# A change to a kernel

A Trainium2 kernel in raw Bass. Each change is traced through the code before it is run; then its result is given, and at the end why.

## The inputs

From the reference program:

~~~python
D_MODEL = 2048
BATCH = 1
SEQ = 128
DEPTH = 1
DEC_BATCH = 1
DEC_SEQ = 128
PAST_LEN = 128
GRID_W = 64
NORM_EPS = 1e-6
M_HEADS = 4
M_QK = 128
M_V = 256
M_CHUNK = 64
M_QK_W = M_HEADS * M_QK
M_V_W = M_HEADS * M_V
M_GATES = 4 * M_HEADS
A_HEADS = 16
A_KV = 4
A_GROUP = A_HEADS // A_KV
A_HD = 64
A_Q_W = A_HEADS * A_HD
A_KV_W = A_KV * A_HD
WINDOW = 128
ROPE_THETA = 10000.0
D_FF = 5632
N_MOD = 9
IN_SIZES = (M_QK_W, M_QK_W, M_V_W, M_V_W, M_GATES, A_Q_W, A_KV_W, A_KV_W, D_MODEL, D_MODEL)
IN_COLS = 2 * M_QK_W + 2 * M_V_W + M_GATES + A_Q_W + 2 * A_KV_W + 2 * D_MODEL
kernel_name = 'hybrid_mlstm_swa_flow_step'
~~~

The reference program's inputs, by name, type and shape:

~~~text
x_prompt: float32 [1, 128, 2048]
x_sample: float32 [1, 128, 2048]
cache_attn_k: float32 [1, 1, 128, 4, 64]
cache_attn_v: float32 [1, 1, 128, 4, 64]
state_mlstm_C: float32 [1, 1, 2, 4, 256, 128]
state_mlstm_n: float32 [1, 1, 2, 4, 128]
state_mlstm_m: float32 [1, 1, 2, 4]
c: float32 [1, 2048]
c_ctx: float32 [2048]
ada_w: float32 [1, 2048, 18432]
ada_b: float32 [1, 18432]
norm_ffn1_w: float32 [1, 2048]
ffn1_wi: float32 [1, 2048, 11264]
ffn1_wo: float32 [1, 5632, 2048]
norm_mix_w: float32 [1, 2048]
w_in: float32 [1, 2048, 8720]
mlstm_gate_b: float32 [1, 16]
mlstm_norm_w: float32 [1, 1024]
attn_q_norm_w: float32 [1, 64]
attn_k_norm_w: float32 [1, 64]
attn_sink: float32 [1, 16]
w_proj_m: float32 [1, 1024, 2048]
w_proj_a: float32 [1, 1024, 2048]
w_out: float32 [1, 2048, 2048]
norm_ffn2_w: float32 [1, 2048]
ffn2_wi: float32 [1, 2048, 11264]
ffn2_wo: float32 [1, 5632, 2048]
~~~

## The kernel

This version passes the check below. Parts that the changes do not touch are left out, as marked.

~~~python
from contextlib import ExitStack
import numpy as np
import concourse.bass as bass
from concourse import mybir
F32 = mybir.dt.float32
F32R = mybir.dt.float32r
ALU = mybir.AluOpType
ACT = mybir.ActivationFunctionType
AX = mybir.AxisListType
P = 128
D = 2048
KD = D // P
GROUPS = 2
CTX, LAT = 0, 1
TOK = GROUPS * P
CH = 512
NCH = D // CH
D_FF = 5632
FCH = D_FF // CH
MH, MQK, MV = 4, 128, 256
AH, AKV, HD = 16, 4, 64
NMOD = 9
EPS = 1e-6
GRID_W = 64
NEG = -3.0e38
# ... lines 26 to 34 left out
NG = 4 * MH
IN_GM = ZCH * CH + NG
U_F1 = 0
FFN_UNITS = 16 + (FCH - 1) * 24 + 8
U_IN = U_F1 + FFN_UNITS
# ... lines 40 to 46 left out
RAW, SPL = 4, 4
SH1, SC1, G1, SH2, SC2, G2, SH3, SC3, G3 = range(NMOD)
# ... lines 49 to 59 stand in the diff
    c = np.zeros((P, C_W), np.float32)
    s, t = np.arange(P)[:, None], np.arange(P)[None, :]
    c[:, C_ID:C_ID + P] = s == t
# ... lines 63 to 81 left out
        self.eng, self.sem, self.n = eng, sem, 0
    def __call__(self, *instructions):
        for ins in instructions:
# ... lines 85 to 87 left out
def build(nc, I, O):
    ctx = ExitStack()
    with ctx:
        def sem(name):
            return ctx.enter_context(nc.semaphore(name))
        def sems(name, n):
            return [sem(f"{name}{i}") for i in range(n)]
        BASE = (nc.sbuf_base + 63) // 64 * 64
        top = [BASE]
        def place(name, shape, dt=F32, at=None):
            if at is not None:
                top[0] = at
            size = 4 * int(np.prod(shape[1:]))
            t = nc.alloc_sbuf_tensor_at(name, shape, dt, offset=top[0])
            top[0] += (size + 31) // 32 * 32
            assert top[0] <= 229344, (name, top[0])
            return t
# ... lines 105 to 111 left out
        cst = place("cst", [P, C_W])
        adacols = place("adacols", [P, NMOD * KD, GROUPS])
        ctile = place("ctile", [P, KD, 32])
        normw = place("normw", [P, 3, KD])
        acol = place("acol", [P, KD, GROUPS])
# ... lines 117 to 123 stand in the diff
        acc = place("acc", [P, GROUPS, D])
        AFTER_ACC = top[0]
        ada_x = place("ada_x", [P, 2, 4, CH], at=SLOT)
# ... lines 127 to 132 left out
        Z = place("Z", [P, GROUPS, ZW], at=SLOT)
        SCR = top[0]
        ada_w_sb = place("ada_w_sb", [P, 4, 4, CH])
# ... lines 136 to 141 stand in the diff
        ada_bias = place("ada_bias", [P, 2, CH])
# ... lines 143 to 172 left out
        n0_rows = place("n0_rows", [2 * MH, P])
# ... lines 174 to 179 stand in the diff
        CT = place("CT", [P, 2 * MH, MV + 1], at=SCR + 16480)
        c_new = place("c_new", [P, 2, MH * 2, MQK], at=SCR + 16480)
        qkT = place("qkT", [P, 4, MH, P], at=SCR + 16480 + 8256)
# ... lines 183 to 189 left out
        kTz_lat = place("kTz_lat", [P, AKV, 2, 2 * P], at=SCR + 16480)
        qT = place("qT", [P, GROUPS, AH // 2, P], at=SCR + 16480 + 8256 + 2048)
        probT = place("probT", [P, 2, CH])
# ... lines 193 to 198 stand in the diff
        mix = place("mix", [P, GROUPS, D], at=SLOT + 16384)
        n_new = place("n_new", [2, MH * P], at=SCR + 16480 + 8256)
        ps = nc.alloc_psum_tensor("ps", [P, 8, CH], F32)
        gate_dram = nc.dram_tensor("gate_dram", (3, KD, GROUPS, P), F32).ap()
        ident = cst[:, C_ID:C_ID + P]
        raw_landed = sems("raw_landed", RAW)
        hi_ready, lo_ready, units_done = sem("hi_ready"), sem("lo_ready"), sem("units_done")
        cst_landed, rows_landed, x_landed = sem("cst_landed"), sem("rows_landed"), sem("x_landed")
# ... lines 207 to 213 stand in the diff
        gT_ps, gT_ready, ada_blk_ready, ada_T_done = sem("gT_ps"), sem("gT_ready"), sem("ada_blk_ready"), sem("ada_T_done")
        ctile_zeroed = sem("ctile_zeroed")
        bias_zeroed, xm_act, acol_ready = sem("bias_zeroed"), sem("xm_act"), sem("acol_ready")
# ... lines 217 to 219 left out
        norm_ps, xm_ready, xT_hi_ready, xT_lo_ready = sem("norm_ps"), sem("xm_ready"), sem("xT_hi_ready"), sem("xT_lo_ready")
# ... lines 221 to 259 left out
        def landed(c, q):
            if q > 1:
                return 16 * (c + 1)
            return 16 * (c + 1 - min(3, (c - 1) // 2 if c > 1 else 0)) if isinstance(c, int) else 16 * (c - 2)
# ... lines 264 to 269 left out
            def ada_load(n, tiles=range(4)):
                c = PRE_CHUNKS[n]
                if 0 in tiles:
                    at_least(sp, ada_rows_done, n - 1)
                    src = I["ada_b"][0:1, c * CH:(c + 1) * CH].broadcast_to([GROUPS, CH])
                    sp.dma_start(ada_bias[0:GROUPS, n % 2, :], src).then_inc(bias_landed[n % 2], 16)
                for q in tiles:
                    w = I["ada_w"][0].rearrange("(q k p) n -> q p k n", k=4, p=P)[q]
                    if n in (3, 5, 7) and q < 2:
                        at_least(sp, ada_used, 4 * n + q - 7 if n > 3 else 0)
                        sp.dma_start(ada_x[:, q, :, :], w[:, :, c * CH:(c + 1) * CH]).then_inc(ada_x_landed[q], 16)
                    else:
                        at_least(sp, ada_used, 4 * n + q - (7 if n in (4, 6, 8) and q < 2 else 3))
                        sp.dma_start(ada_w_sb[:, q, :, :], w[:, :, c * CH:(c + 1) * CH]).then_inc(ada_landed[q], 16)
# ... lines 284 to 354 left out
        def _(pool):
# ... lines 356 to 373 left out
            for d in range(2):
                pool.dma_start(m0_row[32 * d + MH:32 * d + 2 * MH, :],
                             I["state_mlstm_m"][0, 0, d].rearrange("(h a) -> h a", a=1)).then_inc(misc_landed, 16)
            def gate_load(r):
                for g in range(GROUPS):
                    row = gate_dram[r].rearrange("(a k) g p -> g a k p", a=1)[g]
                    pool.dma_start(gate_bc[:, g, :].rearrange("q (k p) -> q k p", p=P),
                                   row.broadcast_to([P, KD, P])).then_inc(gate_landed, 16)
            def gate_store(r, at):
                pool.dma_start(gate_dram[r].rearrange("k g p -> (k g) p"), gate_rows[:, at, :]).then_inc(gate_stored, 16)
# ... lines 384 to 386 left out
            pool.wait_ge(ada_used, 4 * (ADA_PRE + 2 * (FCH - 1)))
# ... lines 388 to 394 stand in the diff
            pool.dma_start(O["new_mlstm_m"][0, 0:1, 1, :], mt[0:1, 1, 0:MH]).then_inc(state_stored, 16)
# ... lines 396 to 405 left out
            chain = Chain(pool, pool_chain)
# ... lines 407 to 413 left out
            for h0, h1 in ((0, AH), (AH, HN)):
# ... lines 415 to 422 left out
                ins = pool.tensor_tensor(z, z, head_tmp[:, 0:n, :], ALU.add)
                if h0 == 0:
                    chain(ins)
            ins.then_inc(rope_done, 1)
# ... lines 427 to 430 left out
            pool.dma_start(m_normw[:], all_rows(I["mlstm_norm_w"], MH * MV)).then_inc(mnorm_landed, 16)
            pool.wait_ge(mnorm_landed, 16)
            for c in range(2):
                pool.wait_ge(z_copied, ZCH - 1 + c)
                zo = Z[:, :, ZO + c * CH:ZO + (c + 1) * CH]
                ins = pool.tensor_tensor(zo, zo, m_normw[:, c * CH:(c + 1) * CH].unsqueeze(1).to_broadcast([P, GROUPS, CH]), ALU.mult)
# ... lines 437 to 450 stand in the diff
        def _(pe):
            def ada_q(c, q):
# ... lines 453 to 457 left out
                else:
                    pe.wait_ge(ada_landed[q], landed(c, q))
# ... lines 460 to 463 left out
                mm.then_inc(ada_used, 1)
            def ada_acc(c):
                for q in range(4):
                    ada_q(c, q)
            def vec_direct(c):
                pe.wait_ge(ada_rows_done, c)
                pe.wait_ge(ada_landed[0], landed(c, 0))
# ... lines 471 to 487 stand in the diff
                for b in range(4):
                    mm = pe.matmul(ps[32 * b:32 * b + 32, 7, 0:P], cst[:, C_SEL:C_SEL + 32],
                                   ada_rows_sb[:, b * P:(b + 1) * P], start=True, stop=True)
                mm.then_inc(ada_sel_done, 1)
            def ada_T(c):
                pe.wait_ge(ada_blk_ready, c + 1)
                pe.transpose(ps[:, 7, P:2 * P], ada_rows_sb[:, 0:P], ident).then_inc(ada_T_done, 1)
# ... lines 495 to 532 left out
            def x_chunk(us, ux, banks, between=None, stage=None):
                for k in range(8):
                    if stage is not None:
                        pe.wait_ge(xT_lo_ready, 8 * stage + k + 1)
                        if k == 0:
                            pe.wait_ge(xm_act, 8 * stage + 1)
                    unit(us + k, ux, xT_hi, xT_lo, 2 * k, banks, k == 0, k == 7)
                    if between:
                        between(k)
# ... lines 542 to 546 left out
            def ffn(f, u0, stage):
# ... lines 548 to 671 left out
                if f == 0:
# ... lines 673 to 690 stand in the diff
                    gate_T((G3,))
                    step(FCH - 1)
                def end_between(n):
                    if n == 0:
# ... lines 695 to 702 stand in the diff
            ada_sel(0)
            ada_T(0)
# ... lines 705 to 710 left out
            pe.wait_ge(ada_cols_done, 2)
            norm0(range(7, 8))
# ... lines 713 to 730 stand in the diff
                    mm = pe.matmul(ps[0:2 * NG, 4, 0:TOK], wg[:, k, :, :].rearrange("p a n -> p (a n)"), xT[:, k, :],
                                   start=(k + half == 0), stop=(k == KD - 1 and half == 1))
# ... lines 733 to 748 left out
            def scan_T():
# ... lines 750 to 752 left out
                pe.transpose(ps[:, 4, 40:40 + 2 * MH], n0_rows[:], cst[0:2 * MH, C_ID:C_ID + 2 * MH]).then_inc(mT_ps, 1)
            def m_last():
                pe.wait_ge(m_ready, 1)
                for d in range(2):
                    last = (P - 1, 0)[d]
# ... lines 758 to 760 left out
            for v in range(16):
# ... lines 762 to 785 stand in the diff
                    m_last()
# ... lines 787 to 921 left out
            def mixed_T(j):
# ... lines 923 to 936 left out
                                          Z[:, g, o:o + P], ident)
# ... lines 938 to 944 stand in the diff
                    pe.wait_ge(z_copied, {8: 5, 16: 6, 32: 7}[b])
# ... lines 946 to 1007 left out
            for j in range(8):
# ... lines 1009 to 1011 left out
                if j == 4:
                    pe.wait_ge(gm_used, NCH)
                if j == 6:
                    pe.wait_ge(mix_ready, NCH)
# ... lines 1016 to 1020 left out
            for n in range(NCH):
                if n >= 2:
                    pe.wait_ge(x_updated, NCH + n - 1)
                for k in range(8 if n < NCH - 1 else 4):
# ... lines 1025 to 1030 stand in the diff
                if g == CTX:
# ... lines 1032 to 1035 left out
        def _(act):
            chain = Chain(act, act_chain)
            def split(us, ux):
                if isinstance(ux, int) and us + ux >= U_END:
                    return
                slot = (us // 2) % RAW
                if us % 2 == 0:
                    act.wait_ge(raw_landed[slot], 16 * (us // 2 // RAW + 1) + ux * 2)
# ... lines 1044 to 1052 stand in the diff
                    w = I["ada_w"][0].rearrange("(q k p) n -> q p k n", k=4, p=P)[q]
                    if macs is None:
                        at_least(act, ada_used, 4 * c + q - 3)
# ... lines 1056 to 1061 stand in the diff
                if before:
# ... lines 1063 to 1071 left out
            def norm0_quarter(q):
# ... lines 1073 to 1079 left out
                for b in range(2):
                    for g in range(GROUPS):
                        k = 4 * q + 2 + b
                        ins = act.activation(xm[:, k, g * P:(g + 1) * P], xm[:, k, g * P:(g + 1) * P], ACT.Identity,
                                             scale=acol[:, k, g:g + 1], bias=adacols[:, SH1 * KD + k, g:g + 1])
# ... lines 1085 to 1122 left out
            def ffn(f, u0):
# ... lines 1124 to 1130 left out
                def ffn_in(i, us, ux, ada=None, last=False, g3=None):
                    first = isinstance(i, int) and i == 0
                    for k in range(16):
                        if not isinstance(i, int) or k or i:
                            split(us + k + AHEAD, ux)
# ... lines 1136 to 1143 stand in the diff
                            ada_load(ada + 2, 0, (1,), (i - 2) * VEC1 + 8)
# ... lines 1145 to 1149 left out
                def step(i, ux, last=False, g3=None):
                    ffn_in(i, u0 + 16, ux, 2 * i + ADA_PRE - 2 if f == 0 else None, last, g3)
                    for k in range(8):
# ... lines 1153 to 1159 stand in the diff
                                ada_load(2 * i + ADA_PRE, 0, (3,))
# ... lines 1161 to 1219 left out
            act.dma_start(cst[:], I["consts"]).then_inc(cst_landed, 16)
            for n, name in enumerate(("c_ctx", "c", "norm_ffn1_w", "norm_mix_w", "norm_ffn2_w")):
# ... lines 1222 to 1227 stand in the diff
            act.wait_ge(ctile_zeroed, 1)
            act.activation(ctile[:, :, 0:GROUPS].rearrange("p k g -> p g k"),
# ... lines 1230 to 1249 left out
            def evict(n):
                c, banks = Z_ORDER[n], (0, 2, 0, 2, 6, 6, 6, 4, 6)[n]
                act.wait_ge(units_done, U_IN + 8 * n + 8)
# ... lines 1253 to 1260 left out
                act.activation(dst, src, ACT.Sigmoid if c in (4, 5) else ACT.Copy).then_inc(z_copied, 1)
# ... lines 1262 to 1269 stand in the diff
                    act.activation(den[:], exp_negm[:], ACT.Ln, bias=1.0).then_inc(softplus_ready, 1)
                if v == 28:
                    act.wait_ge(mt_ready, 1)
                    act.activation(exp_negm[:], mt[:].rearrange("p d c -> p (d c)"), ACT.Exp, scale=-1.0).then_inc(exps_ready, 1)
# ... lines 1274 to 1279 left out
            def decays_of(i):
# ... lines 1281 to 1283 left out
                for hd in range(MH):
                    ins = act.activation(decays[:, i % 2, hd, :], ps[:, 4 + i % 2, hd * P:(hd + 1) * P], ACT.Exp,
                                         bias=apad[:, d, g * MH + hd:g * MH + hd + 1], scale=-1.0)
# ... lines 1287 to 1293 left out
            def exps(i):
# ... lines 1295 to 1297 left out
                for c in range(heads):
                    col = 4 * i + c if i < 4 else AH + 2 * (i - 4) + c
                    ins = act.activation(prob[:, i % 2, c * keys:(c + 1) * keys], ps[:, i % 2, c * keys:(c + 1) * keys],
                                         ACT.Exp, bias=neg_max[:, col:col + 1], accum_out=row_sum[:, col:col + 1])
                ins.then_inc(prob_ready, 1)
# ... lines 1303 to 1305 left out
            def mixed_hi(j):
# ... lines 1307 to 1314 stand in the diff
                        act.copy(qkT[:, n, :, :].rearrange("p h t -> p (h t)"), ps[:, n, :]).then_inc(qkT_copied_act, 1)
# ... lines 1316 to 1364 left out
            def blocks_hi(hi, src_ps, done):
                for j in range(8):
                    act.wait_ge(src_ps, j + 1)
                    act.copy(hi[:, 2 * j:2 * j + 2, :].rearrange("p a t -> p (a t)"), ps[:, j, :]).then_inc(done, 1)
# ... lines 1369 to 1374 stand in the diff
                        act.activation(sgm[:], ps[:, 0:2, :], ACT.Sigmoid).then_inc(sgm_ready, 1)
# ... lines 1376 to 1382 stand in the diff
                split(U_OUT + k + AHEAD, 0)
                if k % 8 == 4 and k > 8:
                    n = k // 8 - 1
                    act.wait_ge(x_updated, NCH + n + 1)
# ... lines 1387 to 1397 left out
        def _(dve):
            chain = Chain(dve, dve_chain)
            def split(us, ux):
                if isinstance(ux, int) and us + ux >= U_END:
                    return
                slot, half = (us // 2) % RAW, us % 2
# ... lines 1404 to 1406 left out
            def ada_rows(c, par, uses):
                dve.wait_ge(ada_used, 4 * c + 4)
                dve.wait_ge(bias_landed[par], uses)
                at_least(dve, ada_T_done, c)
                dve.tensor_tensor(ada_rows_sb[:], ps[:, 6, :], ada_bias[:, par, :], ALU.add).then_inc(ada_rows_done, 1)
# ... lines 1412 to 1415 left out
            def ada_blk(c):
                dve.wait_ge(ada_sel_done, c + 1)
                dve.tensor_copy(ada_rows_sb[:, 0:P], ps[:, 7, 0:P]).then_inc(ada_blk_ready, 1)
            def ada_cols(c):
                dve.wait_ge(ada_T_done, c + 1)
# ... lines 1421 to 1426 stand in the diff
                    acol[:], adacols[:, sc * KD:(sc + 1) * KD, :], 1.0,
                    normw[:, s, :].unsqueeze(2).to_broadcast([P, KD, GROUPS]), ALU.add, ALU.mult).then_inc(acol_ready, 1)
            def variance(s, g, squares):
                dve.wait_ge(sumsq_ready, 2 * NCH * s + squares)
                chain(dve.tensor_reduce(small[:, 8 + g:9 + g], small[:, 4 * g:4 * g + NCH], AX.X, ALU.add))
                dve.tensor_scalar(small[:, 10 + g:11 + g], small[:, 8 + g:9 + g], 1.0 / D, EPS, ALU.mult, ALU.add).then_inc(var_ready, 1)
# ... lines 1433 to 1494 left out
            def ffn(f, u0):
# ... lines 1496 to 1500 left out
                def hT_lo_last():
                    for a in range(2):
                        dve.wait_ge(hT_hi_ready, (FCH + 1) * f + FCH + a)
# ... lines 1504 to 1523 stand in the diff
                        if k or not first:
# ... lines 1525 to 1527 left out
                        if ada is not None:
                            if k == 0:
                                ada_blk(ada - 1)
                            if k == 4:
                                ada_cols(ada - 1)
                                ada_rows(ada, 0, 8 * ada + 16)
                            if k == 8:
# ... lines 1535 to 1541 stand in the diff
                            if not first:
                                dve.wait_ge(hT_ps, FCH * f + i)
                            dve.tensor_tensor(h[:], sg[:], ps[:, 2:4, :], ALU.mult).then_inc(h_done, 1)
                def ffn_out(j, us, ux, ada=None, g3=None):
                    for k in range(8):
                        split(us + k + AHEAD, ux)
                        if ada is not None:
# ... lines 1549 to 1551 left out
                            if k == 6:
                                ada_rows(ada + 1, 1, 8 * ada + 16)
# ... lines 1554 to 1566 stand in the diff
                            banks = 4 if n % 2 == 0 else 2
                            dve.wait_ge(units_done, us + ux + k + 1)
                            dve.wait_ge(acc_done, 45 * f + 4 * j + n + 1)
                            dve.tensor_tensor(acc[:, :, c], acc[:, :, c], ps[:, banks:banks + 2, :], ALU.add).then_inc(acc_done, 1)
                def ffn_end(us):
                    done = 45 * f + 4 * (FCH - 1) + 1
# ... lines 1573 to 1583 left out
                    def third(g):
                        c = cols[2]
                        ins = dve.tensor_tensor(acc[:, g, c], acc[:, g, c], ps[:, 4 + g, :], ALU.add)
# ... lines 1587 to 1674 left out
                if f == 0:
                    with dve.Fori(2, FCH) as i:
# ... lines 1677 to 1683 stand in the diff
                    step(FCH - 1)
                ffn_end(u0 + 16 + 24 * (FCH - 1))
            dve.memset(ada_bias[:], 0.0).then_inc(bias_zeroed, 1)
            dve.memset(ctile[:], 0.0).then_inc(ctile_zeroed, 1)
            dve.wait_ge(ctile_zeroed, 1)
            dve.memset(ctile[:, 0, 16:17], 1.0).then_inc(one_ready, 1)
# ... lines 1690 to 1692 left out
            for t in scan:
                ins = dve.memset(t[:], NEG)
# ... lines 1695 to 1701 stand in the diff
            for g in range(GROUPS):
                variance(0, g, 2 * NCH)
# ... lines 1704 to 1734 left out
            def log_forget():
                dve.wait_ge(softplus_ready, 1)
                den_v = den[:].rearrange("p (d g h) -> p d g h", d=2, g=GROUPS)
                for d in range(2):
                    ins = dve.scalar_tensor_tensor(by_dgh(lf[:])[:, d], f_pre[:, d], 0.0, den_v[:, d], ALU.min, ALU.subtract)
                ins.then_inc(lf_ready, 1)
            def gate_sums():
# ... lines 1742 to 1744 left out
                for d in range(2):
                    ins = dve.tensor_tensor(by_dgh(apad[:, :, 0:GROUPS * MH])[:, d], i_pre[:, d], b_v[:, d], ALU.subtract)
# ... lines 1747 to 1755 left out
            def maxima_cols():
# ... lines 1757 to 1759 left out
                dve.tensor_tensor(mt[:], bcol[:], mcol[:], ALU.add).then_inc(mt_ready, 1)
            def key_weights():
                dve.wait_ge(m_last_ps, 1)
# ... lines 1763 to 1771 stand in the diff
                if v == 17:
# ... lines 1773 to 1781 left out
                if v == 27:
# ... lines 1783 to 1794 stand in the diff
                chain(dve.tensor_reduce(stat[:, 0, HN * g + h0:HN * g + h0 + n], head_tmp[:, 0:n, :], AX.X, ALU.add))
# ... lines 1796 to 1857 left out
            def normalised(g):
# ... lines 1859 to 1862 left out
                dve.tensor_tensor(Z[:, g, ZAQ:ZAK].rearrange("p (h d) -> p h d", d=HD),
                                  ps[:, 4:6, :].rearrange("p a (h d) -> p (a h) d", d=HD),
                                  stat[:, 2, 0:AH].unsqueeze(2).to_broadcast([P, AH, HD]), ALU.mult).then_inc(ha_ready, 1)
# ... lines 1866 to 1871 left out
            for b in range(64):
# ... lines 1873 to 1876 left out
                if b == 46:
# ... lines 1878 to 1884 stand in the diff
                        dve.wait_ge(qkT_ps, n + 1)
# ... lines 1886 to 1970 left out
                if b == 63:
# ... lines 1972 to 1975 left out
                    dve.tensor_tensor(mix[:, :, 0:CH], sgm[:], sga0, ALU.add).then_inc(mix_ready, 1)
            def blocks_lo(lo, hi, hi_done, done):
                for j in range(8):
                    dve.wait_ge(hi_done, j + 1)
                    dve.tensor_tensor(lo[:, 2 * j:2 * j + 2, :].rearrange("p a t -> p (a t)"), ps[:, j, :],
                                      hi[:, 2 * j:2 * j + 2, :].bitcast(F32).rearrange("p a t -> p (a t)"),
                                      ALU.subtract).then_inc(done, 1)
# ... lines 1983 to 1988 stand in the diff
                        dve.tensor_tensor(sgm[:], sgm[:], ps[:, 4:6, :], ALU.mult).then_inc(gm_used, 1)
                    if k == 23:
                        dve.wait_ge(units_done, U_MERGE + 24 + ux)
                        dve.wait_ge(sga_ready, n + 1)
# ... lines 1993 to 2004 stand in the diff
# ... lines 2005 to 2008 left out
                dve.tensor_tensor(x[:, :, c], x[:, :, c], y_tmp[:], ALU.add).then_inc(x_updated, 1)
            dve.wait_ge(ctx_done, 3)
            chain(dve.tensor_tensor(y_tmp[:, CTX, :], ps[:, 2, :], gate_bc[:, CTX, c], ALU.mult))
            dve.tensor_tensor(x[:, CTX, c], x[:, CTX, c], y_tmp[:, CTX, :], ALU.add).then_inc(x_ctx, 1)
# ... lines 2013 to 2028 left out
def kernel(**inputs):
# ... lines 2030 to 2032 left out
    arrays, I, O = {}, {}, {}
# ... lines 2034 to 2036 left out
        I[name] = nc.dram_tensor(f"in_{name}", a.shape, F32, kind="ExternalInput").ap()
    for name, shape in OUTPUTS:
        O[name] = nc.dram_tensor(f"out_{name}", shape, F32, kind="ExternalOutput").ap()
# ... lines 2040 to 2042 left out
~~~

## The check

Each version is built for the chip and then run in the instruction-level simulator with its race detector on. The run must end, and the outputs must be finite and agree with the reference within bounds. A version can fail by a data race, a semaphore race, a deadlock, NaN or inf, wrong values, a read of memory that it has not written, or a refusal by the build. The simulator fills memory that was never written with NaN and refuses most reads of bytes that still belong to an earlier tile. The race detector takes semaphore waits and drains, with what follows from them, as order. Queue order serves between TensorE's matmuls and transposes, except in the row-tile case below; on another engine it does not order a compute instruction's write after an earlier compute instruction's read, whatever the distance. It also counts as data races, when nothing orders them, two engines on one PSUM bank and 32-partition quadrant, reads included; two matmuls from different row tiles of one tiling mode into one bank and quadrant; and two Pool instructions in which different Q7 cores both read or both write the same 16 partitions, the cores being counted from each operand's start partition. A wait on an engine's compute instruction covers its earlier compute instructions. Most reads of SBUF or PSUM bytes last written under another tensor's name are refused, padding included.

## Change 1, to the kernel above

~~~diff
--- before.py
+++ after.py
@@ -49,11 +49,22 @@
 ADA_PRE = 8
 PRE_CHUNKS = [v * 4 + q for q in range(4) for v in (SC1, SH1)] + [4 * G1]
 QT = 6
-VEC1, VEC2 = 20, 28
+VCH = 4 * SC3
+VEC1, VEC = 20, 2 * KD
+VEC_Z = (FCH - 2) * VEC1
+VEC_M = VEC_Z + VEC
+VEC_F2 = VEC_M + 3 * VEC
 MACS1 = {8: (0,), 9: (1, 2), 10: (3, 4), 11: (5, 6), 12: (7, 8), 13: (9, 10), 14: (11, 12), 16: (13, 14), 17: (15,), 18: (16, 17), 19: (18,), 20: (19,)}
-MACS2 = {6: (0,), 7: (1,), 8: (2,), 9: (3,), 10: (4,), 11: (5,), 12: (6,), 13: (7,), 14: (8,), 16: (9,), 18: (10,), 20: (11,), 22: (12, 13),
-         25: (14,), 26: (15,), 27: (16,), 28: (17,), 29: (18,), 30: (19,), 31: (20,), 32: (21,), 33: (22,), 34: (23,), 35: (24,),
-         36: (25,), 37: (26,), 38: (27,)}
+def macs_at(*counts):
+    table, n = {}, 0
+    for slot, many in counts:
+        table[slot] = tuple(range(n, n + many))
+        n += many
+    assert n == VEC
+    return table
+MACS_Z = macs_at(*((v, 2 if v % 2 == 0 else 1) for v in range(2, 23)), (23, 0))
+MACS_M = macs_at(*((v, 2 if v in (1, 3, 4, 6, 8, 9, 11, 13, 14, 16) else 1) for v in range(19)), (20, 1), (21, 1), (22, 1))
+MACS2 = macs_at(*((v, 1) for v in range(6, 15)), (16, 1), (18, 1), (20, 1), (22, 2), *((v, 1) for v in range(25, 33)), *((v, 2) for v in range(33, 37)), (37, 1), (38, 1))
 C_ID, C_TRI, C_MASK, C_COS, C_SIN, C_SEL, C_TWO = 0, 128, 384, 640, 704, 768, 800
 C_W = 816
 def shape_constants():
@@ -117,7 +128,7 @@
         small = place("small", [P, 64])
         gates = place("gates", [P, GROUPS, NG])
         ROWS = top[0]
-        colrows = place("colrows", [80, P])
+        colrows = place("colrows", [112, P])
         diag = place("diag", [P, GROUPS, P], at=ROWS)
         gate_rows = place("gate_rows", [2 * KD, 2, P], at=ROWS)
         SLOT = top[0]
@@ -136,6 +147,7 @@
         AFTER_ADA = top[0]
         vec_acc = place("vec_acc", [P, GROUPS, CH], at=SLOT + 32768)
         assert top[0] <= SCR
+        ada_m = [place("ada_m0", [P, 4, CH], at=SLOT + 8192)]
         gate_bc = place("gate_bc", [P, GROUPS, D], at=SCR + 16384)
         y_tmp = place("y_tmp", [P, GROUPS, CH], at=SCR + 32768 + 4096)
         top[0] = AFTER_ADA
@@ -174,6 +186,7 @@
         stat = place("stat", [P, 3, 2 * (AH + AKV)])
         row_sum = place("row_sum", [P, 2 * AH])
         neg_max = place("neg_max", [P, 2 * AH])
+        biascol = place("biascol", [P, 2 * KD])
         hstat = small[:, 16:48].rearrange("p (a c) -> p a c", a=4)
         num = place("num", [P, NC, MV + 1], at=SCR)
         c_raw = place("c_raw", [P, 2 * MH * 2, MQK], at=SCR)
@@ -193,6 +206,8 @@
         assert top[0] <= END
         hcT_hi = place("hcT_hi", [P, KD, TOK], F32R, at=SCR + (W_AT - SCR) % 256)
         hcT_lo = place("hcT_lo", [P, KD, TOK], F32R)
+        ada_m.append(place("ada_m1", [P, 4, CH]))
+        vec_m = [vec_acc, place("vec_m1", [P, GROUPS, CH]), place("vec_m2", [P, GROUPS, CH])]
         sgm = place("sgm", [P, GROUPS, CH], at=SLOT)
         sga = place("sga", [P, GROUPS, CH])
         sga0 = Z[:, LAT, 0:GROUPS * CH].rearrange("p (g c) -> p g c", g=GROUPS)
@@ -207,7 +222,8 @@
         cols_ps, cond_silu, zeroed = sem("cols_ps"), sem("cond_silu"), sem("zeroed")
         ada_landed, bias_landed = sems("ada_landed", 4), sems("bias_landed", 2)
         ada_x_landed = sems("ada_x_landed", 2)
-        one_ready, mac_done = sem("one_ready"), sem("mac_done")
+        one_ready, mac_done, ada_summed = sem("one_ready"), sem("mac_done"), sem("ada_summed")
+        ada_m_landed = sems("ada_m_landed", 2)
         ada_used, ada_rows_done = sem("ada_used"), sem("ada_rows_done")
         ada_sel_done, ada_cols_done = sem("ada_sel_done"), sem("ada_cols_done")
         sumsq_ready, var_ready, root_ready, diag_ready = sem("sumsq_ready"), sem("var_ready"), sem("root_ready"), sem("diag_ready")
@@ -388,7 +404,8 @@
             gate_load(0)
             pool.wait_ge(gate_rows_ready, FCH - 1)
             gate_store(1, 0)
-            pool.wait_ge(ada_used, 4 * 4 * G3)
+            pool.wait_ge(mac_done, VEC_M)
+            pool.wait_ge(ada_used, 4 * VCH)
             pool.dma_start(c_raw[:], I["state_mlstm_C"][0, 0].rearrange("d h (a p) k -> p (d h a) k", p=P)).then_inc(c_landed, 16)
             pool.wait_ge(mt_ready, 1)
             pool.dma_start(O["new_mlstm_m"][0, 0:1, 0, :], mt[P - 1:P, 0, 0:MH]).then_inc(state_stored, 16)
@@ -437,14 +454,13 @@
             ins.then_inc(zo_ready, 1)
             pool.wait_ge(mix_ready, NCH)
             pool.memset(acc[:], 0.0).then_inc(acc_done, 1)
-            pool.memset(ada_bias[:], 0.0).then_inc(bias_zeroed, 1)
             pool.wait_ge(units_done, U_OUT)
             pool.wait_ge(gate_stored, 32)
             gate_load(1)
             pool.wait_ge(gate_rows_ready, FCH)
             gate_store(2, 0)
             pool.wait_ge(gate_stored, 48)
-            pool.wait_ge(ada_used, 4 * NMOD * NCH)
+            pool.wait_ge(mac_done, VEC_F2 + 4 * VEC)
             pool.wait_ge(x_updated, 2 * NCH)
             gate_load(2)
         @blk.tensor
@@ -471,17 +487,24 @@
                 for j in range(4):
                     mm = pe.matmul(ps[32 * j:32 * j + 32, 6, :], ctile[:, j, :], ada_w_sb[:, 0, j, :], start=True, stop=False)
                 mm.then_inc(ada_used, 1)
-            def vec_sum(c, done, first):
-                if first:
-                    pe.wait_ge(ada_rows_done, c)
+            def vec_sum(c, done):
                 pe.wait_ge(ada_landed[3], landed(c, 3))
                 pe.wait_ge(mac_done, done)
                 flat = ctile[:].rearrange("p k c -> p (k c)")
                 for j in range(2):
-                    pe.matmul(ps[32 * j:32 * j + 32, 6, :], flat[:, 16 - j:48 - j], vec_acc[:, j, :], start=first, stop=True)
+                    pe.matmul(ps[32 * j:32 * j + 32, 6, :], flat[:, 16 - j:48 - j], vec_acc[:, j, :], start=False, stop=True)
                 for j in range(2, 4):
-                    mm = pe.matmul(ps[32 * j:32 * j + 32, 6, :], ctile[:, 12 + j, :], ada_w_sb[:, 3, j, :], start=first, stop=True)
-                mm.then_inc(ada_used, 4 if first else 3)
+                    mm = pe.matmul(ps[32 * j:32 * j + 32, 6, :], ctile[:, 12 + j, :], ada_w_sb[:, 3, j, :], start=False, stop=True)
+                mm.then_inc(ada_used, 3)
+            def column_sums(c, accs, done):
+                pe.wait_ge(ada_cols_done, c)
+                pe.wait_ge(mac_done, done)
+                for n, vec in enumerate(accs):
+                    for b in range(4):
+                        for g in range(GROUPS):
+                            at = 8 * n + 2 * b + g
+                            mm = pe.matmul(ps[:, 6, at:at + 1], vec[:, g, b * P:(b + 1) * P], ctile[:, 0, 16:17], start=True, stop=True)
+                mm.then_inc(ada_summed, len(accs))
             def ada_sel(c):
                 pe.wait_ge(ada_rows_done, c + 1)
                 at_least(pe, ada_cols_done, c)
@@ -673,18 +696,13 @@
                     with pe.Fori(2, FCH) as i:
                         def between(n):
                             if n == 2:
-                                vec_sum(2 * i + ADA_PRE - 1, (i - 1) * VEC1, False)
+                                vec_sum(2 * i + ADA_PRE - 1, (i - 1) * VEC1)
                         step(i, between, 2 * i + ADA_PRE - 2)
                 else:
                     with pe.Fori(1, 5) as t:
-                        c = t + 4 * G3 - 1
                         def between(n):
                             if n == 0:
-                                vec_sum(c, t * VEC2 + (FCH - 2) * VEC1, True)
-                            if n == 1:
-                                ada_sel(c)
-                            if n == 2:
-                                ada_T(c)
+                                column_sums(t + 4 * G3 - 1, [vec_acc], t * VEC + VEC_F2)
                         step(2 * t)
                         step(2 * t + 1, between)
                     pe.wait_ge(ada_cols_done, 4 * NMOD)
@@ -695,8 +713,8 @@
                         ada_T(ADA_PRE + 2 * (FCH - 1) - 1)
                 ffn_out(FCH - 1, u0 + 16 + 24 * (FCH - 1), 0, True, end_between if f == 0 else None)
             pe.wait_ge(cst_landed, 16)
-            pe.wait_ge(rows_landed, 80)
-            pe.transpose(ps[:, 0, 0:80], colrows[:, :], cst[0:80, C_ID:C_ID + 80]).then_inc(cols_ps, 1)
+            pe.wait_ge(rows_landed, 96)
+            pe.transpose(ps[:, 0, 0:112], colrows[:, :], cst[0:112, C_ID:C_ID + 112]).then_inc(cols_ps, 1)
             pe.wait_ge(cond_silu, 1)
             pe.wait_ge(one_ready, 1)
             ada_acc(0)
@@ -713,18 +731,7 @@
             ffn(0, U_F1, 0)
             norm(1)
             for m in range(2):
-                def between(k):
-                    a = 4 * SC3 + m
-                    if k == 3:
-                        if m == 0:
-                            pe.wait_ge(xm_ready, 12)
-                            pe.wait_ge(xm_act, 12)
-                        ada_acc(a)
-                    if k == 5:
-                        ada_sel(a)
-                    if k == 6:
-                        ada_T(a)
-                x_chunk(U_IN + 8 * m, 0, 2 * m, between, 1 if m == 0 else None)
+                x_chunk(U_IN + 8 * m, 0, 2 * m, None, 1 if m == 0 else None)
             pe.wait_ge(wg_ready, 1)
             for k in range(KD):
                 for half, xT in enumerate((xT_hi, xT_lo)):
@@ -762,24 +769,19 @@
                 if v % 8 == 0:
                     pe.wait_ge(z_copied, v // 8 + 1)
                 unit(U_IN + 16 + v, 0, xT_hi, xT_lo, 2 * (v % 8), 2 * (v // 8), v % 8 == 0, v % 8 == 7)
-                a = 4 * SC3 + 2 + v // 8
                 if v == 0:
                     gate_values()
                 if v == 1:
-                    pe.wait_ge(ada_cols_done, 4 * SC3 + 2)
+                    pe.wait_ge(ada_cols_done, VCH)
                     gate_T((G2,))
-                if v in (3, 11):
-                    ada_acc(a)
                 if v == 4:
                     gate_sums()
                 if v == 5:
                     pe.wait_ge(gate_rows_ready, FCH - 1)
-                if v in (5, 13):
-                    ada_sel(a)
-                if v in (6, 14):
-                    ada_T(a)
                 if v == 7:
                     gate_rows_T()
+                if v == 8:
+                    column_sums(VCH, [vec_acc], VEC_M)
                 if v == 10:
                     scan_T()
                 if v == 12:
@@ -938,7 +940,7 @@
                 mm.then_inc(hcT_ps, 1)
             qk_T(0)
             qk_T(1)
-            pe.wait_ge(ada_cols_done, 4 * G3)
+            pe.wait_ge(ada_cols_done, VCH + 1)
             for b in range(64):
                 k = b % 8
                 if b in (8, 16, 32):
@@ -1025,6 +1027,8 @@
                     if n == 0:
                         pe.wait_ge(mixT_lo_ready, min(k + 2, 8))
                     unit(U_OUT + 8 * n + k, 0, xT_hi, xT_lo, 2 * k, 2 * (n % 2), k == 0, k == 7)
+                    if n == 1 and k == 1:
+                        column_sums(VCH + 1, vec_m, VEC_F2)
             for g in range(GROUPS):
                 for k in range(4, 8):
                     mm = unit(U_OUT + 24 + k, 0, xT_hi, xT_lo, 2 * k, 2, False, k == 7, groups=(g,))
@@ -1044,9 +1048,9 @@
                 at_least(act, units_done, us + ux - SPL + 1)
                 half = us % 2
                 act.copy(w_hi[:, us % SPL, :, :], raw_w[:, slot, 2 * half:2 * half + 2, :]).then_inc(hi_ready, 1)
-            def ada_load(c, par, tiles=range(4), macs=None):
+            def ada_load(c, par, tiles=range(4), macs=None, bias=True):
                 src = I["ada_b"][0:1, bass.ds(c * CH, CH)].broadcast_to([GROUPS, CH])
-                if 0 in tiles:
+                if bias and 0 in tiles:
                     at_least(act, ada_rows_done, c - 1)
                     act.dma_start(ada_bias[0:GROUPS, par, :], src).then_inc(bias_landed[par], 16)
                 for q in tiles:
@@ -1056,6 +1060,11 @@
                     else:
                         act.wait_ge(mac_done, macs)
                     act.dma_start(ada_w_sb[:, q, :, :], w[:, :, bass.ds(c * CH, CH)]).then_inc(ada_landed[q], 16)
+            def ada_vec(c, tiles, landed, quarters, done):
+                act.wait_ge(mac_done, done)
+                for q in quarters:
+                    w = I["ada_w"][0].rearrange("(q k p) n -> q p k n", k=4, p=P)[q]
+                    act.dma_start(tiles[q], w[:, :, bass.ds(c * CH, CH)]).then_inc(landed[q], 16)
             squares = []
             def sumsq(s, n, g):
                 before = [i for i, (t, h) in enumerate(squares) if h == g]
@@ -1136,8 +1145,7 @@
                         if not first and k == (2 if isinstance(i, int) and i == 1 else 0):
                             hT_hi_of(i - 1)
                         if g3 is not None and k == 0:
-                            act.wait_ge(bias_zeroed, 2)
-                            ada_load(g3, 0)
+                            ada_vec(g3, [ada_w_sb[:, q, :, :] for q in range(4)], ada_landed, range(4), (g3 - 4 * G3) * VEC + VEC_F2)
                         if ada is not None and k == 4:
                             ada_load(ada + 1, 1, (1, 2, 0, 3))
                         if ada is not None and k == 13:
@@ -1153,7 +1161,7 @@
                         split(u0 + 32 + k + AHEAD, ux)
                         if f == 0:
                             if k == 0:
-                                ada_load(2 * i + ADA_PRE, 0, (0,))
+                                ada_load(2 * i + ADA_PRE, 0, (0,), bias=not last)
                             if k == 3 and not last:
                                 ada_load(2 * i + ADA_PRE, 0, (2,), (i - 2) * VEC1 + 16)
                             if k == 6 and not last:
@@ -1222,6 +1230,7 @@
                 src = I[name].rearrange("(k p) -> k p", p=P) if len(I[name].shape) == 1 else \
                     I[name].rearrange("a (k p) -> (a k) p", p=P)
                 act.dma_start(colrows[16 * n:16 * n + 16, :], src).then_inc(rows_landed, 16)
+            act.dma_start(colrows[80:112, :], I["ada_b"][0:1, VCH * CH:].rearrange("a (k p) -> (a k) p", p=P)).then_inc(rows_landed, 16)
             act.dma_start(x[:, CTX, :], I["x_prompt"][0]).then_inc(x_landed, 16)
             act.dma_start(x[:, LAT, :], I["x_sample"][0]).then_inc(x_landed, 16)
             act.wait_ge(cols_ps, 1)
@@ -1262,8 +1271,6 @@
             for v in range(32):
                 if v:
                     split(U_IN + v + AHEAD, 0)
-                if v in (4, 12, 20):
-                    ada_load(4 * SC3 + 1 + v // 8, 1 - v // 8 % 2)
                 if v == 18:
                     act.wait_ge(absf_ready, 1)
                     chain(act.activation(exp_negm[:], absf[:], ACT.Exp, scale=-1.0))
@@ -1307,8 +1314,11 @@
                 act.wait_ge(hcT_ps, j + 1)
                 act.copy(hcT_hi[:, 2 * j:2 * j + 2, :].rearrange("p a t -> p (a t)"),
                          ps[:, (0, 1, 2, 3, 2, 3, 0, 1)[j], :]).then_inc(hcT_hi_ready, 1)
+            m_tiles, m_landed = [ada_m[q % 2][:] for q in range(4)], [ada_m_landed[q % 2] for q in range(4)]
             for b in range(64):
                 split(U_B + b + AHEAD, 0)
+                if b in (60, 62):
+                    ada_vec(VCH + 1, m_tiles, m_landed, ((b - 60) // 2,), VEC_M)
                 if b == 0:
                     for n in range(2):
                         act.wait_ge(qkT_ps, n + 1)
@@ -1369,6 +1379,15 @@
             def merge(n, ux):
                 for k in range(24):
                     split(U_MERGE + k + AHEAD, ux)
+                    base = VEC_M + (n - 1) * VEC
+                    if k == 6:
+                        ada_vec(VCH + n, m_tiles, m_landed, (2,), base + 8)
+                    if k == 11:
+                        ada_vec(VCH + n, m_tiles, m_landed, (3,), base + 16)
+                    if k == 16 and n < NCH - 1:
+                        ada_vec(VCH + n + 1, m_tiles, m_landed, (0,), base + 24)
+                    if k == 23 and n < NCH - 1:
+                        ada_vec(VCH + n + 1, m_tiles, m_landed, (1,), base + VEC)
                     if k == 7:
                         act.wait_ge(units_done, U_MERGE + 8 + ux)
                         act.wait_ge(mix_ready, n)
@@ -1376,7 +1395,7 @@
                     if k == 15:
                         act.wait_ge(units_done, U_MERGE + 16 + ux)
                         act.activation(sga[:], ps[:, 2:4, :], ACT.Sigmoid).then_inc(sga_ready, 1)
-            with act.Fori(1, NCH) as n:
+            for n in range(1, NCH):
                 merge(n, n * 24)
             blocks_hi(xT_hi, mixT_ps, mixT_hi_ready)
             for k in range(8 * NCH - 3):
@@ -1421,6 +1440,29 @@
                 at = PRE_CHUNKS[c] if isinstance(c, int) and c < ADA_PRE else c
                 dve.tensor_copy(adacols[:, bass.ds(4 * at, 4), :],
                                 ps[:, 7, P:2 * P].rearrange("p (b x) -> p b x", x=32)[:, :, 0:GROUPS]).then_inc(ada_cols_done, 1)
+            def sum_cols(c, many=1):
+                dve.wait_ge(ada_summed, c + many - VCH)
+                dve.tensor_tensor(adacols[:, bass.ds(4 * c, 4 * many), :],
+                                  ps[:, 6, 0:8 * many].rearrange("p (b g) -> p b g", g=GROUPS),
+                                  biascol[:, bass.ds(4 * c - 4 * VCH, 4 * many)].unsqueeze(2).to_broadcast([P, 4 * many, GROUPS]),
+                                  ALU.add).then_inc(ada_cols_done, many)
+            def products(table, k0, c, base, v, tiles=None, sems=None, counts=None, acc=vec_acc):
+                for n in table.get(v, ()):
+                    k, g = k0 + n // 2, n % 2
+                    q, j = k // 4, k % 4
+                    if g == 0 and (j == 0 or n == 0):
+                        if tiles:
+                            dve.wait_ge(sems[q], counts[q])
+                        else:
+                            dve.wait_ge(ada_landed[q], landed(c, q))
+                    w = tiles[q][:, j, :] if tiles else ada_w_sb[:, q, j, :]
+                    scale = ctile[:, k, g:g + 1]
+                    if n < 2:
+                        ins = dve.tensor_scalar(acc[:, g, :], w, scale, None, ALU.mult)
+                    else:
+                        dve.wait_ge(mac_done, base + n - 1)
+                        ins = dve.scalar_tensor_tensor(acc[:, g, :], w, scale, acc[:, g, :], ALU.mult, ALU.add)
+                    ins.then_inc(mac_done, 1)
             def scale(s, sc):
                 dve.wait_ge(ada_cols_done, 4 * (sc + 1))
                 dve.scalar_tensor_tensor(
@@ -1504,20 +1546,8 @@
                         dve.tensor_tensor(hT_lo[:, 2 * a:2 * a + 2, :].rearrange("p b t -> p (b t)"), ps[:, 4 + a, :],
                                           hT_hi[:, 2 * a:2 * a + 2, :].bitcast(F32).rearrange("p b t -> p (b t)"),
                                           ALU.subtract).then_inc(hT_lo_ready, 1)
-                def products(table, k0, c, base, v):
-                    for n in table.get(v, ()):
-                        k, g = k0 + n // 2, n % 2
-                        q, j = k // 4, k % 4
-                        if g == 0 and (j == 0 or n == 0):
-                            dve.wait_ge(ada_landed[q], landed(c, q))
-                        scale = ctile[:, k, g:g + 1]
-                        if n < 2:
-                            ins = dve.tensor_scalar(vec_acc[:, g, :], ada_w_sb[:, q, j, :], scale, None, ALU.mult)
-                        else:
-                            dve.wait_ge(mac_done, base + n - 1)
-                            ins = dve.scalar_tensor_tensor(vec_acc[:, g, :], ada_w_sb[:, q, j, :], scale, vec_acc[:, g, :],
-                                                           ALU.mult, ALU.add)
-                        ins.then_inc(mac_done, 1)
+                def g3_products(c, base, v):
+                    products(MACS2, 0, c, base, v, [ada_w_sb[:, q, :, :] for q in range(4)], ada_landed, [landed(c - 3, q) for q in range(4)])
                 def ffn_in(i, us, ux, ada=None, g3=None):
                     first = isinstance(i, int) and i == 0
                     for k in range(16):
@@ -1535,7 +1565,7 @@
                                 ada_blk(ada)
                             products(MACS1, 4, ada + 1, (i - 2) * VEC1, k)
                         if g3:
-                            products(MACS2, 0, g3[1], g3[2], g3[0] + k)
+                            g3_products(g3[1], g3[2], g3[0] + k)
                         if k == 15:
                             dve.wait_ge(units_done, us + ux + 16)
                             dve.wait_ge(silu_done, FCH * f + i + 1)
@@ -1554,13 +1584,9 @@
                             products(MACS1, 4, ada + 1, (j - 1) * VEC1, 16 + k)
                         if g3:
                             v, c, base = g3
-                            products(MACS2, 0, c, base, v + 16 + k)
-                            if v and k == 2:
-                                ada_rows(c, 0, (c - 15) * 16)
+                            g3_products(c, base, v + 16 + k)
                             if v and k == 4:
-                                ada_blk(c)
-                            if v and k == 6:
-                                ada_cols(c)
+                                sum_cols(c)
                         if k % 2:
                             n = k // 2
                             c = slice(n * CH, (n + 1) * CH)
@@ -1677,7 +1703,7 @@
                         step(i, 2 * i + ADA_PRE - 2)
                 else:
                     with dve.Fori(1, 5) as t:
-                        c, base = t + 4 * G3 - 1, (t - 1) * VEC2 + (FCH - 2) * VEC1
+                        c, base = t + 4 * G3 - 1, (t - 1) * VEC + VEC_F2
                         step(2 * t, g3=(0, c, base))
                         step(2 * t + 1, g3=(24, c, base))
                     gates_copy((G3,), FCH)
@@ -1695,7 +1721,8 @@
             ins.then_inc(zeroed, 1)
             dve.wait_ge(cols_ps, 1)
             dve.wait_ge(cond_silu, 1)
-            chain(dve.tensor_copy(normw[:].rearrange("p s k -> p (s k)"), ps[:, 0, 32:80]))
+            chain(dve.tensor_copy(normw[:].rearrange("p s k -> p (s k)"), ps[:, 0, 32:80]),
+                  dve.tensor_copy(biascol[:], ps[:, 0, 80:112]))
             ada_rows(0, 0, 16)
             ada_blk(0)
             ada_cols(0)
@@ -1763,9 +1790,11 @@
                 for d in range(2):
                     dve.tensor_tensor(wk[:, :, d], apad[:, d, 0:MH], ps[:, 5, 4 * d:4 * d + 4], ALU.subtract).then_inc(wk_arg, 1)
             for v in range(32):
-                a = 4 * SC3 + v // 8
                 if v:
                     split(U_IN + v + AHEAD, 0)
+                products(MACS_Z, 0, VCH, VEC_Z, v)
+                if v == 26:
+                    sum_cols(VCH)
                 if v == 16:
                     dve.wait_ge(gT_ps, 1)
                     dve.tensor_copy(gT[:], ps[0:2 * NG, 4, 0:TOK]).then_inc(gT_ready, 1)
@@ -1783,12 +1812,6 @@
                     maxima_cols()
                 if v == 29:
                     key_weights()
-                if v % 8 == 4:
-                    ada_rows(a, a % 2, 16 * (a // 2 + 1))
-                if v % 8 == 6:
-                    ada_blk(a)
-                if v % 8 == 7:
-                    ada_cols(a)
             def head_squares(g, h0, n):
                 z = Zqk[:, g, h0 * HD:(h0 + n) * HD].rearrange("p (h d) -> p h d", d=HD)
                 chain(dve.tensor_tensor(head_tmp[:, 0:n, :], z, z, ALU.mult))
@@ -1878,7 +1901,6 @@
                     normalised(CTX)
                 split(U_B + b + AHEAD, 0)
                 if b == 0:
-                    dve.wait_ge(ada_used, 4 * 4 * G3)
                     dve.tensor_copy(CT[:, :, MV:MV + 1].rearrange("p n a -> p (n a)"), ps[:, 4, 40:40 + 2 * MH]).then_inc(CT_copied, 1)
                 if b == 1:
                     for n in range(2, 4):
@@ -1983,6 +2005,9 @@
             def merge(n, ux):
                 for k in range(24):
                     split(U_MERGE + k + AHEAD, ux)
+                    products(MACS_M, 0, VCH + n, VEC_M + (n - 1) * VEC, k, [ada_m[0], ada_m[1], ada_m[0], ada_m[1]],
+                             [ada_m_landed[0], ada_m_landed[1], ada_m_landed[0], ada_m_landed[1]],
+                             [32 * n - 16, 32 * n - 16, 32 * n, 32 * n], vec_m[n - 1])
                     if k == 19:
                         dve.wait_ge(units_done, U_MERGE + 20 + ux)
                         dve.wait_ge(sgm_ready, n + 1)
@@ -1993,12 +2018,14 @@
                         dve.tensor_tensor(sga[:], sga[:], ps[:, 6:8, :], ALU.mult).then_inc(ga_used, 1)
                         dve.wait_ge(ga_used, n + 1)
                         dve.tensor_tensor(mix[:, :, bass.ds(n * CH, CH)], sgm[:], sga[:], ALU.add).then_inc(mix_ready, 1)
-            with dve.Fori(1, NCH) as n:
+            for n in range(1, NCH):
                 merge(n, n * 24)
             blocks_lo(xT_lo, xT_hi, mixT_hi_ready, mixT_lo_ready)
             for n in range(NCH):
                 for k in range(8 if n < NCH - 1 else 5):
                     split(U_OUT + 8 * n + k + AHEAD, 0)
+                    if n == 1 and k == 4:
+                        sum_cols(VCH + 1, 3)
                 c = slice(n * CH, (n + 1) * CH)
                 if n == NCH - 1:
                     scale(2, SC3)
~~~

### Trace

1. Hunks in order.
- Constants: VEC2 (28) is replaced by VEC = 32. VCH = 28, VEC_Z = 9·20 = 180, VEC_M = 212, VEC_F2 = 308. There are new slot tables.
- Tiles: colrows has 112 rows; ada_m0 is at SLOT+8192; biascol, ada_m1, vec_m1 and vec_m2 are new.
- Semaphores: ada_summed and ada_m_landed are new.
- Pool: the c_raw load waits on mac_done 212; the second ada_bias memset goes; the last gate load waits on mac_done 436.
- PE: column_sums (bank 6, N=1 matmuls) replaces the select and transpose path for chunks 28 to 35.
- ACT: ada_vec loads, the bias rows DMA and an unrolled merge.
- DVE: products is moved out, sum_cols is added, merge is unrolled, and a wait at b == 0 goes.

2. Tables. MACS_Z: slots 2..22 have 11 even slots of two and 10 odd of one, 32. MACS_M: 19 slots plus ten doubles gives 29, plus three gives 32. MACS2: 9+3+2+8+8+2 = 32. The assertion holds three times.

3. Start-up. Five loads of 16 plus one more give rows_landed 96, which PE waits for. `ada_b[0:1, VCH*CH:]` starts at 14336 of 18432, so 4096 values make 32 rows of 128, which fill rows 80..111. The transpose writes ps[:,0,0:112], and biascol is copied from columns 80:112 in the same chain as normw. Every row that is read has been written.

4. Chunk 28 data. The last FFN1 step issues quarter 0 and, through `ada_load(ada + 2, 0, (1,), ...)`, quarter 1. Quarters 2 and 3 come from omitted lines; the old code also needed them for `ada_acc(28)`. landed(28,q) is 16·29 for q>1 and 16·26 for q<2, since three early chunks went to ada_x. The counts agree.

5. Does `column_sums(VCH, [vec_acc], VEC_M)` at PE v == 8 deadlock? PE has issued unit U_IN+24 by then. DVE finishes mac 212 at its v = 22, just after its split of unit U_IN + 22 + AHEAD. PE's scan_T and later sums lie beyond that point, and the printed gate work DVE needs before it comes from PE v = 0..7 or from before that loop. DVE's sum_cols waits at v = 26, after PE's v = 8. No cycle appears.

6. Bank 6 in this phase. PE waits ada_cols_done 28, after the last DVE read of chunk 27. Units at v = 0..15 use banks 0 to 3. The gate transposes' consumer is waited for at v == 5. Before the b loop reuses bank 6, `pe.wait_ge(ada_cols_done, VCH + 1)` holds PE until sum_cols has read. Each single start/stop matmul has its own column; a later start clears bits, not data, as the Trainium skill's PSUM page states. The sums survive.

7. Layout. PE writes column 8n+2b+g; sum_cols views 0:8·many as (b g), so four blocks per accumulator land at adacols 4c+4n+b. The biascol index is 4c−112. ada_summed: 1 after chunk 28, 4 after the three, 5..8 in FFN2. sum_cols waits for 1, 4, 5..8. ada_cols_done goes 28, 29, 32, 33..36, which matches PE's waits. DVE takes only one tensor from PSUM.

8. The removed DVE wait at b == 0 protected CT over ada_w_sb. PE's reads ended at ada_used 112, which DVE waited for in ada_rows(27). DVE's own reads end at mac 212; PE waits for that and DVE waits ada_summed, so its write follows its reads by semaphore. The c_raw DMA waits mac_done 212.

9. vec_acc, SLOT+32768..36864, is inside Z: LAT columns 3580..4603. Can an eviction hit it before PE reads it? Evictions 0 to 2 come by then. Z_ORDER is omitted; Pool's waits put the two o chunks last, and qk_T needs the first chunks early, so nothing printed shows chunk 6, 7 or 8 that early.

10. Merge loads. n=1: quarters 0 and 1 at b = 60 and 62; landed 16. ACT k=6 waits 212+8 (DVE v4) and refills ada_m0, count 32; k=11 waits 212+16 (v9). DVE needs quarter 2 at v10, quarter 3 at v15. At k=16 the wait is base+24, at k=23 base+32. n=2 needs 48 then 64; n=3 needs 80 then 96. No two loads share a semaphore in flight, and every overwrite follows its reads. DVE reaches each count with splits ACT has already made.

11. Does ada_m0 collide? It covers SLOT+8192..16384. sgm and sga end at 8192; mix starts at 16384. Old Z readers there end with mixed_T; ACT's mixed_hi waits hcT_ps, but its call slots are omitted. hcT feeds the units near b = 56 to 63, so placement before b = 60 is plausible. acc's memset waits mix_ready 4, after the last product at v22.

12. ada_m1 starts at SCR+32768 plus under 256 bytes, vec_m1 near +40960, vec_m2 near +45056, ending near +49152. y_tmp, +36864..40960, is written after DVE waits on the mixT chain, which follows mix_ready and so the products. y_tmp ends before vec_m1. The places of biascol, mt and stat are not printed; overlap with them cannot be decided.

13. PE's column_sums at output n=1, k=1 overwrites bank 6, last read as transpose block 6. PE has waited mixT_lo_ready 8 at n=0, and DVE's lo read follows ACT's hi. mac 308 is complete.

14. FFN2. ACT waits 308, 340, ... before reloading; landed(c−3,q) at c=32 gives 480 (30th load) and 432 (27th), both correct. Products finish at slot 38, before PE's between(0) in the second ffn_out; sum_cols comes at k=4. vec_acc is rewritten only after ada_summed. Pool's last load waits 436. The unused ada_bias needs no second clear.

15. Unrolled merge: ux = 24n as an int gives raw_landed an added 48n, three loads per slot. No unit passes U_END.

16. Weighing. No printed line fails. The riskiest accesses are the ada_vec loads at b = 60 and 62, over Z and SCR bytes, closed by the hcT_ps wait if it stands earlier; biascol's long life at an unprinted address is next. The forecast is a pass, with those as the remaining doubt.

Verdict before the run: it passes the check (chance of passing: 69 in 100).

### Result

The version passed the check. It also gave the right result on a Trainium2 chip.

## Why change 1 passed

A near version failed with a semaphore race:

~~~text
SemaphoreRace: The program ends on core 0 but no engine of the core is ordered after these semaphore increments. Wait for each on core 0 before the program ends (a plain Pool drain also waits for Pool's own DMAs):
  semaphore $117 bias_landed0: Activation (I-7486) (incremented it to 240)
~~~

From that version to this one:

~~~diff
--- before.py
+++ after.py
@@ -1049,7 +1049,7 @@
                 half = us % 2
                 act.copy(w_hi[:, us % SPL, :, :], raw_w[:, slot, 2 * half:2 * half + 2, :]).then_inc(hi_ready, 1)
-            def ada_load(c, par, tiles=range(4), macs=None):
+            def ada_load(c, par, tiles=range(4), macs=None, bias=True):
                 src = I["ada_b"][0:1, bass.ds(c * CH, CH)].broadcast_to([GROUPS, CH])
-                if 0 in tiles:
+                if bias and 0 in tiles:
                     at_least(act, ada_rows_done, c - 1)
                     act.dma_start(ada_bias[0:GROUPS, par, :], src).then_inc(bias_landed[par], 16)
@@ -1162,5 +1162,5 @@
                         if f == 0:
                             if k == 0:
-                                ada_load(2 * i + ADA_PRE, 0, (0,))
+                                ada_load(2 * i + ADA_PRE, 0, (0,), bias=not last)
                             if k == 3 and not last:
                                 ada_load(2 * i + ADA_PRE, 0, (2,), (i - 2) * VEC1 + 16)
~~~

The tightest spot is the last FFN1 step. Chunk 28 no longer goes through `ada_rows`, whose `dve.wait_ge(bias_landed[par], uses)` was the wait for its bias DMA. The removed loop called it with `16 * (a // 2 + 1)`, which is 240 for a = 28.

`ada_load(2 * i + ADA_PRE, 0, (0,), bias=not last)` has c = 20 + 8 = 28 at i = 10, so with `last` true the bias DMA is skipped while quarter 0 is still loaded. The bias of chunk 28 now comes from `biascol`.

The near version lacked the flag. It issued that DMA: even chunks 0 to 28 make 15 loads, 15·16 = 240, exactly "incremented it to 240" on `bias_landed0`. Nothing waited for that value.

The rule comes from the message: every DMA increment must be ordered before the program ends. The later bias loads went away with their waits: `ada_vec` carries no bias DMA, and the calls at v in (4, 12, 20) are deleted. The new `ada_m_landed` and `ada_summed` increments are waited for up to their last values, 96 and 8. What the near version does on a chip is not run.

The trace in hindsight. The forecast was right. The step closest to the fault was step 4, which followed quarter 0 through the last FFN1 step but never asked about the bias DMA in the same call; step 14 spoke only of the clear of `ada_bias`. So the removed `bias_landed` wait, the near version's fault, was not examined. Steps 6 to 8, 10, 13 and 14 did close the new waits and reuses. Step 4 (quarters 2 and 3), step 5 (split lead), step 9 (`Z_ORDER`), step 11 (`mixed_hi` placement) and step 12 (`biascol` neighbours) rested on left-out lines; the pass settles these doubts for the check, and the correct chip result shows no harm there in that run.

To carry over. When a change removes the consumer of a DMA's semaphore, look for every call that still issues that DMA, including a prefetch in an earlier phase, and check that its final increment is still waited for before the program ends.
